# A change to a kernel

A Trainium2 kernel in Tile. Each change is traced through the code before it is run; then its result is given, and at the end why.

## The inputs

From the reference program:

~~~python
D_MODEL = 1024
BATCH = 1
SEQ = 2048
DEPTH = 2
N_A = DEPTH // 2
N_B = DEPTH - N_A
PLE_DIM = 256
EPS = 1e-6
ROPE_THETA = 10000.0
A_HEADS = 4
A_DQK = 128
A_DV = 256
A_QK = A_HEADS * A_DQK
A_VW = A_HEADS * A_DV
A_CONV = 4
A_CHUNK = 64
A_COLS = 2 * A_QK + 3 * A_VW + 2 * A_HEADS
B_KV_HEADS = 4
B_HD = 128
DILATED_GROUPS = ((128, 1), (512, 4), (2048, 16))
B_GROUPS = len(DILATED_GROUPS)
B_QW = B_GROUPS * B_KV_HEADS * B_HD
B_VW = B_KV_HEADS * B_HD
B_COLS = B_QW + B_VW
Q_BLOCK = 128
kernel_name = "yoco_mlstm_dilated_swa_ple"
_drawn_inputs = setup_inputs
def setup_inputs(seed: int = 0) -> dict:
    key = jax.random.key(seed)
    ks = jax.random.split(key, 24)
    nrm = jax.random.normal
    f32 = jnp.float32
    x = nrm(ks[0], (BATCH, SEQ, D_MODEL), f32)
    p = nrm(ks[1], (DEPTH, BATCH, SEQ, PLE_DIM), f32)
    norm_a = 1.0 + 0.05 * nrm(ks[2], (N_A, D_MODEL), f32)
    w_in_a = nrm(ks[3], (N_A, D_MODEL, A_COLS), f32) * D_MODEL ** -0.5
    conv_a = nrm(ks[4], (N_A, A_CONV, 2 * A_QK), f32) * A_CONV ** -0.5
    b_i = 0.1 * nrm(ks[5], (N_A, A_HEADS), f32)
    b_f = jnp.linspace(3.0, 6.0, A_HEADS, dtype=f32)[None, :] + 0.1 * nrm(ks[6], (N_A, A_HEADS), f32)
    b_gate_a = jnp.concatenate([b_i, b_f], axis=-1)
    hnorm_a = 1.0 + 0.05 * nrm(ks[7], (N_A, A_VW), f32)
    w_out_a = nrm(ks[8], (N_A, A_VW, D_MODEL), f32) * A_VW ** -0.5
    norm_kv = 1.0 + 0.05 * nrm(ks[9], (D_MODEL,), f32)
    w_kv = nrm(ks[10], (D_MODEL, 2 * B_VW), f32) * D_MODEL ** -0.5
    knorm = 1.0 + 0.05 * nrm(ks[11], (B_HD,), f32)
    norm_b = 1.0 + 0.05 * nrm(ks[12], (N_B, D_MODEL), f32)
    w_in_b = nrm(ks[13], (N_B, D_MODEL, B_COLS), f32) * D_MODEL ** -0.5
    qnorm_b = 1.0 + 0.05 * nrm(ks[14], (N_B, B_HD), f32)
    w_out_b = nrm(ks[15], (N_B, B_VW, D_MODEL), f32) * B_VW ** -0.5
    ple_norm = 1.0 + 0.05 * nrm(ks[16], (DEPTH, D_MODEL), f32)
    w_ple_gate = nrm(ks[17], (DEPTH, D_MODEL, D_MODEL), f32) * D_MODEL ** -0.5
    w_ple = nrm(ks[18], (DEPTH, PLE_DIM, D_MODEL), f32) * PLE_DIM ** -0.5
    return {"x": x, "p": p, "norm_a": norm_a, "w_in_a": w_in_a, "conv_a": conv_a,
            "b_gate_a": b_gate_a, "hnorm_a": hnorm_a, "w_out_a": w_out_a,
            "norm_kv": norm_kv, "w_kv": w_kv, "knorm": knorm,
            "norm_b": norm_b, "w_in_b": w_in_b, "qnorm_b": qnorm_b, "w_out_b": w_out_b,
            "ple_norm": ple_norm, "w_ple_gate": w_ple_gate, "w_ple": w_ple}
def setup_inputs(seed=0):
    import zlib
    import numpy as np
    out = dict(_drawn_inputs(seed))
    spreads = {}
    factors = {'norm_kv': 8.0, 'knorm': 8.0, 'norm_b': 8.0, 'qnorm_b': 8.0, 'ple_norm': 5.356}
    for name, (base, spread) in spreads.items():
        noise = np.random.default_rng([zlib.crc32(name.encode()), seed]).standard_normal(out[name].shape)
        drawn = base * np.exp(spread * noise) if base else spread * noise
        out[name] = __import__('jax').numpy.asarray(drawn.astype(out[name].dtype))
    for name, factor in factors.items():
        out[name] = (out[name] * factor).astype(out[name].dtype)
    return out
~~~

## The kernel

This version passes the check below.

~~~python
from contextlib import ExitStack
import concourse.bass as bass
import concourse.tile as tile
from concourse import bass_utils, mybir
from concourse.masks import make_identity
from concourse._compat import with_exitstack
F32 = mybir.dt.float32
F32R = mybir.dt.float32r
BF16 = mybir.dt.bfloat16
AF = mybir.ActivationFunctionType
ALU = mybir.AluOpType
P = 128
SEQ = 2048
DM = 1024
T = 512
NT = T // P
NG = SEQ // T
KD = DM // P
NH = 4
DV = 256
EPS = 1e-6
ZN = 344
BIG = 1.0e30
PRE = 400
EVAC = 40
EVZ = 60
Y0 = 3
Z1, Z2 = 6, 7
SL = 7
W0 = 4
NL = 2
EX = 3
HO = {0: (6,), 1: (7, 2), 2: (3,), 3: (4,), 4: (5,)}
BK = 4
R1, R2 = 4, 6
N1, N2 = 1, 6
WARM = 24
@with_exitstack
def trunk_kernel(ctx: ExitStack, tc: tile.TileContext, I: dict, O: dict, upto: int = 9):
    nc = tc.nc
    out = O["out"]
    const = ctx.enter_context(tc.tile_pool(name="const", bufs=1))
    dram = ctx.enter_context(tc.tile_pool(name="dram", bufs=1, space=bass.MemoryType.DRAM))
    psum = ctx.enter_context(tc.tile_pool(name="psum", bufs=8, space=bass.MemoryType.PSUM))
    wp = ctx.enter_context(tc.tile_pool(name="wp", bufs=1))
    xp = ctx.enter_context(tc.tile_pool(name="xp", bufs=12))
    tm = ctx.enter_context(tc.tile_pool(name="tm", bufs=2))
    sm = ctx.enter_context(tc.tile_pool(name="sm", bufs=2))
    def bank():
        return psum.tile([P, 512], F32, name="bank", tag="bank")
    ident = const.tile([P, P], F32, name="ident")
    make_identity(nc, ident)
    ones = const.tile([P, P], F32, name="ones")
    nc.vector.memset(ones, 1.0)
    onesr = const.tile([P, P], F32R, name="onesr")
    nc.vector.tensor_copy(onesr, ones)
    mhalf = const.tile([P, 4], F32, name="mhalf")
    nc.vector.memset(mhalf, -0.5)
    gam = const.tile([P, 6, KD], F32, name="gam")
    ready = {}
    with tc.high_priority(offset=2 * PRE):
        nc.scalar.dma_start(gam, I["gam"])
        warm = const.tile([P, 4], F32, name="warm")
        nc.scalar.activation(warm, mhalf, AF.Tanh)
        wb = bank()
        for _ in range(WARM):
            nc.tensor.matmul(wb[:, 0:P], onesr, onesr, start=True, stop=True)
    def constants():
        nc.sync.dma_start(convw, I["conv"])
        nc.sync.dma_start(bgate, I["bgate"].broadcast_to([P, 8]))
        nc.sync.dma_start(qkg, I["qkg"].broadcast_to([P, 2 * P]).rearrange("p (a d) -> p a d", a=2))
        nc.sync.dma_start(masks, I["masks"])
    G_A, G_H, G_KV, G_B, G_P = 0, 1, 2, 3, 4
    convw = const.tile([P, KD, 4], F32, name="convw")
    bgate = const.tile([P, 8], F32, name="bgate")
    qkg = const.tile([P, 2, P], F32, name="qkg")
    masks = const.tile([P, 3, P], F32, name="masks")
    def scratch(name, shape):
        return O[name] if name in O else dram.tile(shape, F32, name=name)
    h2d = scratch("h2d", [NG, KD, P, T])
    kd = scratch("kd", [SEQ, 512])
    vd = scratch("vd", [SEQ, 512])
    qd = scratch("qd", [SEQ, 1536])
    zd = scratch("zd", [SEQ, 512])
    o1d = scratch("o1d", [SEQ, 520])
    o2d = scratch("o2d", [SEQ, 520])
    rowd = dram.tile([NG * NT, NH, 2, P], F32, name="rowd")
    def split(dst_h, dst_l, src, scale):
        nc.scalar.mul(dst_h, src, scale)
        if isinstance(scale, float) and scale == 1.0:
            nc.vector.tensor_tensor(dst_l, src, dst_h.bitcast(F32), op=ALU.subtract)
        else:
            nc.vector.scalar_tensor_tensor(
                dst_l, src, scale, dst_h.bitcast(F32), op0=ALU.mult, op1=ALU.subtract)
    def raw_piece(src, n):
        raw = wp.tile([P, n], F32, name="wraw", tag="wraw", bufs=5)
        nc.sync.dma_start(raw, src)
        return raw
    side = []
    def pump():
        while side:
            try:
                next(side[0])
                return
            except StopIteration:
                side.pop(0)
    def drain():
        while side:
            pump()
    def weights(src, n, scale):
        raw = raw_piece(src, n)
        wh = wp.tile([P, n], F32R, name="wh", tag="wh", bufs=5)
        wl = wp.tile([P, n], F32R, name="wl", tag="wl", bufs=5)
        split(wh, wl, raw, scale)
        return wh, wl
    def by_tile(src, n, X, scale):
        W = []
        for k in range(len(X)):
            with tc.high_priority(offset=PRE):
                W.append(weights(src[k], n, scale))
        acc = []
        for i in range(NT):
            acc.append(bank())
            cs = slice(i * P, (i + 1) * P)
            for k, ((wh, wl), (xh, xl)) in enumerate(zip(W, X)):
                for j, (w, x) in enumerate(((wh, xh), (wl, xh), (wh, xl))):
                    nc.tensor.matmul(acc[i], w[:, cs], x, start=k + j == 0, stop=k == len(X) - 1 and j == 2)
        return acc
    def project(src, n, nk, X, feat, scale=None, hooks={}, order=None):
        acc = [bank() for _ in range(NT)]
        order = order or range(nk)
        for step, k in enumerate(order):
            xh, xl = X[k]
            sc = 1.0 if scale is None else scale if isinstance(scale, float) else scale[:, k:k + 1]
            if k in ready:
                wh, wl = ready.pop(k)
            else:
                with tc.high_priority(offset=PRE):
                    wh, wl = weights(src[k], n, sc)
            for i in range(NT):
                cs = slice(i * P, (i + 1) * P)
                for j, (w, x) in enumerate(((wh, xh), (wl, xh), (wh, xl))):
                    first = step == 0 and j == 0
                    last = step == nk - 1 and j == 2
                    if feat:
                        nc.tensor.matmul(acc[i], w[:, cs], x, start=first, stop=last)
                    else:
                        nc.tensor.matmul(acc[i][:, :n], x[:, cs], w, start=first, stop=last)
            if step in hooks:
                hooks[step]()
            pump()
        return acc
    def new_x():
        return (xp.tile([P, T], F32R, name="xh", tag="xh"), xp.tile([P, T], F32R, name="xl", tag="xl"))
    def transposed(tiles, ks, scale, X):
        for k in ks:
            tp = bank()
            for t in range(NT):
                nc.tensor.transpose(tp[:, t * P:(t + 1) * P], tiles[t][:, k * P:(k + 1) * P], ident)
            X[k] = new_x()
            split(*X[k], tp, scale[:, k:k + 1] if scale is not None else 1.0)
    def rsqrt(dst, src, mul, n):
        t = sm.tile([P, 4], F32, name="rsq", tag="rsq", bufs=4)
        nc.vector.tensor_scalar(t[:, :n], src, mul, EPS, op0=ALU.mult, op1=ALU.add)
        nc.gpsimd.tensor_tensor(dst, t[:, :n], mhalf[:, :n], op=ALU.pow)
    def sumsq(dst, src):
        jk = sm.tile([P, 512], BF16, name="jk", tag="jk", bufs=1)
        n = src.shape[-1]
        nc.scalar.activation(jk[:, :n], src, AF.Square, accum_out=dst)
    def pj(n=512):
        return sm.tile([P, n], F32, name="pj", tag="pj", bufs=8)
    def squares(acc, k, src, eng=nc.gpsimd):
        if k == 0:
            nc.scalar.activation(acc, src, AF.Square)
        else:
            sq = sm.tile([P, T], F32, name="sq", tag="sq", bufs=2)
            nc.scalar.activation(sq, src, AF.Square)
            eng.tensor_tensor(acc, acc, sq, op=ALU.add)
    def new_acc():
        return sm.tile([P, T], F32, name="acc", tag="acc", bufs=2)
    def token_rstd(acc):
        ps = bank()
        for t in range(NT):
            nc.tensor.matmul(ps[:, t:t + 1], acc[:, t * P:(t + 1) * P], ones[:, 0:1], start=True, stop=True)
        r = sm.tile([P, NT], F32, name="rst", tag="rst", bufs=4)
        rsqrt(r, ps[:, 0:NT], 1.0 / DM, NT)
        return r
    def spread(rst):
        rh = sm.tile([P, NT], F32R, name="rh", tag="rh", bufs=2)
        rl = sm.tile([P, NT], F32, name="rl", tag="rl", bufs=2)
        nc.vector.tensor_copy(rh, rst)
        nc.vector.tensor_tensor(rl, rst, rh.bitcast(F32), op=ALU.subtract)
        parts = []
        for r in (rh.bitcast(F32), rl):
            dg = sm.tile([P, NT, P], F32R, name="dg", tag="sq", bufs=2)
            nc.vector.tensor_tensor(dg, ident.unsqueeze(1).broadcast_to([P, NT, P]),
                                    r.unsqueeze(2).broadcast_to([P, NT, P]), op=ALU.mult)
            parts.append(dg)
        return parts
    def row_rstd(parts, tag="rb"):
        ps = bank()
        for j, dg in enumerate(parts):
            nc.tensor.matmul(ps, onesr, dg.rearrange("p t s -> p (t s)"), start=j == 0, stop=j == 1)
        rb = sm.tile([P, T], F32, name="rb", tag=tag, bufs=1)
        nc.scalar.copy(rb, ps)
        return rb
    def rstd_hooks(st, sq, k0, k1, tag="rb"):
        def first():
            st["r"] = token_rstd(sq)
            st["d"] = spread(st["r"])
        return {k0: first, k1: lambda: st.update(rb=row_rstd(st["d"], tag))}
    def tok(g):
        return slice(g * T, (g + 1) * T)
    def mix_out(src, nk, X, res, l, order=None, hooks={}):
        h = tm.tile([P, KD, T], F32, name="h", tag="v", bufs=1)
        for k in range(KD):
            nc.sync.dma_start(h[:, k], res[k])
        sq = new_acc()
        X2 = []
        for grp in range(2):
            acc = project(src[grp], 512, nk, X, True, order=order, hooks=hooks if grp == 0 else {})
            with tc.high_priority(offset=EVAC):
                for i in range(NT):
                    k = grp * NT + i
                    nc.vector.tensor_tensor(h[:, k], acc[i], h[:, k], op=ALU.add)
                    X2.append(new_x())
                    split(*X2[k], h[:, k], gam[:, G_P + l, k:k + 1])
                    squares(sq, k, h[:, k])
        return h, X2, sq
    def ple(l, g, h, X, sq, done, hooks1={}):
        pT = []
        for k in range(2):
            with tc.high_priority(offset=PRE):
                praw = raw_piece(I["pT"][l, g, k], T)
                pT.append(new_x())
                split(*pT[k], praw, 1.0)
        st = {}
        hooks = rstd_hooks(st, sq, R1, R2)
        for grp in range(2):
            acc = project(I["w_pg"][l, grp], 512, 8, X, True, hooks=hooks1 if grp else hooks)
            rb = st["rb"]
            ths = []
            with tc.high_priority(offset=EVAC):
                for i in range(NT):
                    th = pj()
                    nc.vector.tensor_tensor(th, acc[i], rb, op=ALU.mult)
                    nc.scalar.activation(th, th, AF.Tanh, scale=0.5)
                    ths.append(th)
            if (l, g, grp) == (1, NG - 1, 1):
                acc = by_tile(I["w_p"][l, grp], 512, pT, 0.5)
            else:
                acc = project(I["w_p"][l, grp], 512, 2, pT, True, 0.5)
            with tc.high_priority(offset=EVAC):
                for i in range(NT):
                    k = grp * NT + i
                    nc.vector.scalar_tensor_tensor(ths[i], ths[i], 1.0, acc[i], op0=ALU.add, op1=ALU.mult)
                    nc.vector.tensor_tensor(h[:, k], h[:, k], ths[i], op=ALU.add)
                    done(k, h[:, k])
    pa = ExitStack()
    ap = pa.enter_context(tc.tile_pool(name="ap", bufs=1))
    tail = ap.tile([P, KD, 3], F32, name="tail")
    nc.vector.memset(tail, 0.0)
    cstate = ap.tile([P, NH, DV + 1], F32, name="cstate")
    nc.vector.memset(cstate, 0.0)
    mcar = ap.tile([NH, 1], F32, name="mcar")
    nc.vector.memset(mcar, 0.0)
    CQK = 0.25 * P ** -0.5
    ahead = {}
    def norms(g):
        sq = new_acc()
        for k in range(KD):
            raw = wp.tile([P, T], F32, name="xraw", tag="xraw", bufs=2)
            nc.sync.dma_start(raw, I["xT"][g, k])
            squares(sq, k, raw)
        ahead[g] = st = {}
        return rstd_hooks(st, sq, N1, N2, "rba")
    def a_in(g):
        X = []
        if g == 0:
            sq = new_acc()
        for k in range(KD):
            with tc.high_priority(offset=PRE):
                raw = raw_piece(I["xT"][g, k], T)
                X.append(new_x())
                split(*X[k], raw, gam[:, G_A, k:k + 1])
                if g == 0 and k < W0:
                    ready[k] = weights(I["w_q"][k], 512, 1.0)
                if g == 0:
                    squares(sq, k, raw, nc.vector)
        if g == 0:
            constants()
        if g:
            st, hooks = ahead.pop(g), {}
        else:
            st = {}
            hooks = rstd_hooks(st, sq, 5, 7)
        qk = ap.tile([P, 2 * NH, T], F32, name="qk", tag="qk", bufs=1)
        for s, seg in enumerate(("q", "k")):
            acc = project(I["w_" + seg], 512, 8, X, True, hooks=hooks if s == 0 else {})
            rst, rb = st["r"], st["rb"]
            us = []
            with tc.high_priority(offset=EVAC):
                for i in range(NH):
                    ct = s * NH + i
                    u = pj(T + 3)
                    us.append(u)
                    nc.gpsimd.tensor_copy(u[:, 0:3], tail[:, ct])
                    nc.vector.tensor_tensor(u[:, 3:], acc[i], rb, op=ALU.mult)
                    nc.gpsimd.tensor_copy(tail[:, ct], u[:, T:])
            for i in range(NH):
                ct = s * NH + i
                u = us[i]
                cv = pj()
                nc.scalar.mul(cv, u[:, 0:T], convw[:, ct, 0:1])
                for j in range(1, 4):
                    nc.vector.scalar_tensor_tensor(
                        cv, u[:, j:j + T], convw[:, ct, j:j + 1], cv, op0=ALU.mult, op1=ALU.add)
                nc.scalar.activation(u[:, 0:T], cv, AF.Tanh, scale=0.5)
                nc.vector.scalar_tensor_tensor(qk[:, ct], u[:, 0:T], 1.0, cv, op0=ALU.add, op1=ALU.mult)
        half = sm.tile([P, NT], F32, name="halfa", tag="halfa", bufs=2)
        nc.vector.tensor_scalar_mul(half, rst, 0.5)
        z = ap.tile([P, NT, DM], F32, name="z", tag="z", bufs=1)
        ga = sm.tile([P, NT, 8], F32, name="ga", tag="ga", bufs=2)
        def zproj(grp, hooks={}):
            acc = project(I["w_z"][grp], ZN, 8, X, False, hooks=hooks)
            w = ZN if grp < 2 else ZN - 8
            c0 = grp * ZN
            with tc.high_priority(offset=EVZ):
                for t in range(NT):
                    nc.scalar.activation(z[:, t, c0:c0 + w], acc[t][:, :w], AF.Tanh, scale=half[:, t:t + 1])
                    nc.vector.scalar_tensor_tensor(
                        z[:, t, c0:c0 + w], z[:, t, c0:c0 + w], 1.0, acc[t][:, :w], op0=ALU.add, op1=ALU.mult)
                    if grp == 2:
                        nc.vector.scalar_tensor_tensor(
                            ga[:, t], acc[t][:, w:ZN], rst[:, t:t + 1], bgate, op0=ALU.mult, op1=ALU.add)
        zproj(2)
        log_forget(ga)
        pre = []
        side.append(iter(range(Y0)))
        side.extend(mlstm_pre(pre, qk, t, g * NT + t, ga[:, t]) for t in range(NT))
        v = tm.tile([P, NT, NH, DV + 1], F32, name="v", tag="v", bufs=1)
        nc.vector.memset(v[:, :, :, DV:], 1.0)
        for grp in range(2):
            acc = project(I["w_v"][grp], 512, 8, X, False)
            with tc.high_priority(offset=EVAC):
                for t in range(NT):
                    nc.scalar.mul(v[:, t, 2 * grp:2 * grp + 2, 0:DV],
                                  acc[t].rearrange("p (h d) -> p h d", h=2), rst[:, t:t + 1])
        o = ap.tile([P, NT, DM], F32, name="o", tag="qk", bufs=1)
        nx = norms(g + 1) if g + 1 < NG else {}
        def times(t, c0, c1):
            nc.vector.tensor_tensor(z[:, t, c0:c1], z[:, t, c0:c1], o[:, t, c0:c1], op=ALU.mult)
        def seq(hp):
            side.extend(mlstm(pre[t], v[:, t], o[:, t], rst[:, t:t + 1], hp,
                              lambda t=t: times(t, 2 * ZN, DM), NT * hp + t < SL) for t in range(NT))
        for grp in range(2):
            if grp == 1:
                drain()
                seq(0)
                seq(1)
            acc = project(I["w_o"][grp], 512, 8, X, False)
            cs = slice(grp * 512, grp * 512 + 512)
            with tc.high_priority(offset=EVAC):
                for t in range(NT):
                    nc.scalar.activation(o[:, t, cs], acc[t], AF.Tanh, scale=half[:, t:t + 1])
                    nc.gpsimd.tensor_scalar_add(o[:, t, cs], o[:, t, cs], 1.0)
        zproj(0, nx)
        for t in range(NT):
            times(t, 0, ZN)
        Y = {}
        def turn(*ks):
            transposed([z[:, t] for t in range(NT)], ks, gam[:, G_H], Y)
        zproj(1, {Z1: lambda: turn(0), Z2: lambda: turn(1)})
        drain()
        for t in range(NT):
            times(t, ZN, 2 * ZN)
        return Y, turn
    def log_forget(ga):
        f = ga[:, :, 4:8]
        def st(name):
            return sm.tile([P, NT, NH], F32, name=name, tag=name, bufs=1)
        e, s, s2, pl = st("ge"), st("gs"), st("gs2"), st("gp")
        nc.vector.scalar_tensor_tensor(e, f, -1.0, f, op0=ALU.mult, op1=ALU.max)
        nc.scalar.activation(e, e, AF.Exp, scale=-1.0)
        nc.vector.tensor_scalar_add(s, e, 2.0)
        nc.vector.reciprocal(s, s)
        nc.vector.tensor_tensor(s, s, e, op=ALU.mult)
        nc.vector.tensor_tensor(s2, s, s, op=ALU.mult)
        nc.vector.tensor_scalar_mul(pl, s2, 1.0 / 17.0)
        for n in (15, 13, 11, 9, 7, 5, 3):
            nc.vector.scalar_tensor_tensor(pl, pl, 1.0 / n, s2, op0=ALU.add, op1=ALU.mult)
        nc.vector.scalar_tensor_tensor(pl, pl, 1.0, s, op0=ALU.add, op1=ALU.mult)
        nc.vector.tensor_scalar_min(f, f, 0.0)
        nc.vector.scalar_tensor_tensor(f, pl, -2.0, f, op0=ALU.mult, op1=ALU.add)
    def ml():
        return ap.tile([P, NH, P], F32, name="ml", tag="ml", bufs=13)
    def mlstm_pre(pre, qk, t, n, ga):
        ts_ = slice(t * P, (t + 1) * P)
        pg = bank()
        nc.tensor.transpose(pg[0:NH, 0:P], ga[:, 0:4], ident)
        nc.tensor.transpose(pg[0:NH, P:2 * P], ga[:, 4:8], ident)
        def rt(name):
            return ap.tile([NH, P], F32, name=name, tag=name, bufs=1)
        b, a, wr, gr = rt("rb_"), rt("ra_"), rt("rw_"), rt("rg_")
        rows = ap.tile([NH, 2, P], F32, name="rows", tag="rows", bufs=1)
        A, IR = rows[:, 0], rows[:, 1]
        nc.vector.tensor_tensor_scan(b, ones[0:NH], pg[0:NH, P:2 * P], 0.0, op0=ALU.mult, op1=ALU.add)
        nc.vector.tensor_tensor(a, pg[0:NH, 0:P], b, op=ALU.subtract)
        nc.vector.tensor_tensor_scan(A, ones[0:NH], a, mcar, op0=ALU.mult, op1=ALU.max)
        nc.vector.tensor_scalar(IR, A, mcar, None, op0=ALU.subtract)
        nc.scalar.activation(IR, IR, AF.Exp, scale=-1.0)
        nc.sync.dma_start(rowd[n], rows)
        br = ap.tile([P, NH, 2, P], F32, name="br", tag="br", bufs=1)
        nc.sync.dma_start(br.rearrange("p h a s -> p (h a s)"),
                          rowd[n:n + 1].rearrange("n h a s -> n (h a s)").broadcast_to([P, NH * 2 * P]))
        nc.vector.tensor_scalar(wr, a, A[:, P - 1:P], None, op0=ALU.subtract)
        nc.scalar.activation(wr, wr, AF.Exp)
        nc.vector.tensor_tensor(gr, A, b, op=ALU.add)
        nc.vector.tensor_copy(mcar, gr[:, P - 1:P])
        nc.vector.tensor_scalar_max(gr, gr, -88.0)
        nc.scalar.activation(gr, gr, AF.Exp, scale=-1.0)
        yield
        yield
        cp = bank()
        for j, r in enumerate((a, wr, gr)):
            nc.tensor.transpose(cp[:, j * NH:(j + 1) * NH], r, ident[0:NH, 0:NH])
        cols = sm.tile([P, 3, NH], F32, name="cols", tag="cols", bufs=5)
        nc.vector.tensor_copy(cols, cp[:, :3 * NH].rearrange("p (n h) -> p n h", n=3))
        AB, IB = br[:, :, 0], br[:, :, 1]
        kp = bank()
        for h in range(NH):
            nc.tensor.transpose(kp[:, h * P:(h + 1) * P], qk[:, NH + h, ts_], ident)
        kt = ml()
        nc.vector.scalar_tensor_tensor(
            kt, kp.rearrange("p (h s) -> p h s", h=NH), CQK,
            cols[:, 1].unsqueeze(2).broadcast_to([P, NH, P]), op0=ALU.mult, op1=ALU.mult)
        yield
        ed = ml()
        for h in range(NH):
            nc.vector.scalar_tensor_tensor(
                ed[:, h], AB[:, h], cols[:, 0, h:h + 1], masks[:, 2], op0=ALU.subtract, op1=ALU.max)
        nc.scalar.activation(ed, ed, AF.Exp, scale=-1.0)
        qi = ml()
        nc.gpsimd.tensor_tensor(qi, qk[:, 0:NH, ts_], IB, op=ALU.mult)
        dec = sm.tile([P, NH], F32, name="dec", tag="dec", bufs=5)
        nc.gpsimd.tensor_copy(dec, IB[:, :, P - 1])
        sp = bank()
        for h in range(NH):
            nc.tensor.matmul(sp[:, h * P:(h + 1) * P], qk[:, NH + h, ts_], qk[:, h, ts_], start=True, stop=True)
        wt = ml()
        nc.vector.scalar_tensor_tensor(
            wt, sp.rearrange("p (h s) -> p h s", h=NH), CQK, ed, op0=ALU.mult, op1=ALU.mult)
        pre.append((wt, qi, kt, dec, cols))
        yield
    def mlstm(pre, v, o, rst, hp, done, slack):
        wt, qi, kt, dec, cols = pre
        dn = sm.tile([P, NH], F32, name="dn", tag="dn", bufs=2)
        ss = sm.tile([P, 2], F32, name="ssm", tag="ssm", bufs=2)
        for h in (2 * hp, 2 * hp + 1):
            np_ = bank()
            nc.tensor.matmul(np_[:, :DV + 1], wt[:, h], v[:, h], start=True, stop=False)
            nc.tensor.matmul(np_[:, :DV + 1], qi[:, h], cstate[:, h], start=False, stop=True)
            up = bank()
            nc.tensor.matmul(up[:, :DV + 1], kt[:, h], v[:, h], start=True, stop=True)
            nc.vector.scalar_tensor_tensor(
                cstate[:, h], cstate[:, h], dec[:, h:h + 1], up[:, :DV + 1], op0=ALU.mult, op1=ALU.add)
            nc.scalar.activation(dn[:, h:h + 1], np_[:, DV:DV + 1], AF.Abs)
            nc.vector.tensor_tensor(dn[:, h:h + 1], dn[:, h:h + 1], cols[:, 2, h:h + 1], op=ALU.max)
            nc.vector.reciprocal(dn[:, h:h + 1], dn[:, h:h + 1])
            hc = slice(h * DV, (h + 1) * DV)
            nc.vector.scalar_tensor_tensor(
                o[:, hc], np_[:, 0:DV], dn[:, h:h + 1], o[:, hc], op0=ALU.mult, op1=ALU.mult)
            sumsq(ss[:, h - 2 * hp:h - 2 * hp + 1], o[:, hc])
            if h == 2 * hp:
                yield
        rr = sm.tile([P, 2], F32, name="rr", tag="rr", bufs=4)
        rsqrt(rr, ss, 0.25 / DV, 2)
        yield
        nc.vector.tensor_scalar(rr, rr, rst, 0.25, op0=ALU.mult, op1=ALU.mult)
        for h in (2 * hp, 2 * hp + 1):
            hc = slice(h * DV, (h + 1) * DV)
            nc.vector.tensor_scalar(o[:, hc], o[:, hc], rr[:, h - 2 * hp:h - 2 * hp + 1], None, op0=ALU.mult)
        if hp:
            done()
        if slack:
            yield
    def a_out(g, X, turn):
        hooks = {s: lambda k=k: turn(*k) for s, k in HO.items()}
        h, X, sq = mix_out(I["w_out_a"], 8, X, I["xT"][g], 0, (0, 1, 6, 7, 2, 3, 4, 5), hooks)
        sq2 = new_acc()
        X2 = []
        def done(k, hk):
            X2.append(new_x())
            split(*X2[k], hk, 1.0)
            squares(sq2, k, hk)
            nc.sync.dma_start(h2d[g, k], hk)
        ple(0, g, h, X, sq, done)
        return X2, sq2
    def rope_table(g, t, which):
        n = g * NT + t
        cst = sm.tile([P, P], F32, name="cst", tag="cst", bufs=2)
        nc.sync.dma_start(cst, I["cs"][n * P:(n + 1) * P, :])
        tab = sm.tile([P, 2, 2, 64], F32, name="tab", tag=f"tab{which}", bufs=NT)
        q = qkg[:, which].rearrange("p (a d) -> p a d", a=2)
        c, s = cst[:, 0:64], cst[:, 64:128]
        for a in range(2):
            nc.gpsimd.tensor_tensor(tab[:, 0, a], q[:, a], c, op=ALU.mult)
            nc.gpsimd.tensor_tensor(tab[:, 1, a], q[:, 1 - a], s, op=ALU.mult)
        nc.gpsimd.tensor_scalar_mul(tab[:, 1, 0], tab[:, 1, 0], -1.0)
        return tab
    def b_in(g, X, sq, late=lambda: None):
        def rows(t):
            return slice(g * T + t * P, g * T + (t + 1) * P)
        def normrope(acc, t, which, scale, dst, tab):
            q4 = acc.rearrange("p (h a d) -> p h a d", h=NH, a=2)
            ob, tt = pj(), pj()
            t4 = tt.rearrange("p (h a d) -> p h a d", h=NH, a=2)
            for a in range(2):
                nc.vector.tensor_tensor(
                    t4[:, :, a], q4[:, :, 1 - a], tab[:, 1:2, a].broadcast_to([P, NH, 64]), op=ALU.mult)
            o3 = ob.rearrange("p (h c) -> p h c", h=NH)
            nc.vector.tensor_tensor(
                o3, acc.rearrange("p (h c) -> p h c", h=NH),
                tab[:, 0:1].rearrange("p b a d -> p b (a d)").broadcast_to([P, NH, P]), op=ALU.mult)
            ss = sm.tile([P, NH], F32, name="ssb", tag="ssb", bufs=4)
            for hh in range(NH):
                sumsq(ss[:, hh:hh + 1], acc[:, hh * P:(hh + 1) * P])
            nc.vector.tensor_tensor(ob, ob, tt, op=ALU.add)
            nc.gpsimd.tensor_scalar(ss, ss, r2[:, t:t + 1], EPS, op0=ALU.mult, op1=ALU.add)
            rq = sm.tile([P, NH], F32, name="rq", tag="rq", bufs=4)
            nc.gpsimd.tensor_tensor(rq, ss, mhalf, op=ALU.pow)
            nc.gpsimd.tensor_scalar(rq, rq, rst[:, t:t + 1], scale, op0=ALU.mult, op1=ALU.mult)
            nc.gpsimd.tensor_tensor(o3, o3, rq.unsqueeze(2).broadcast_to([P, NH, P]), op=ALU.mult)
            nc.sync.dma_start(dst, ob)
        tabk = [rope_table(g, t, 0) for t in range(NT)]
        st = {}
        acc = project(I["w_kv"][0], 512, 8, X, False, gam[:, G_KV], hooks={5: lambda: st.update(r=token_rstd(sq))})
        rst = st["r"]
        half = sm.tile([P, NT], F32, name="halfb", tag="halfb", bufs=2)
        nc.vector.tensor_scalar_mul(half, rst, 0.5)
        r2 = sm.tile([P, NT], F32, name="r2", tag="r2", bufs=2)
        nc.vector.scalar_tensor_tensor(r2, rst, 1.0 / P, rst, op0=ALU.mult, op1=ALU.mult)
        with tc.high_priority(offset=EVAC):
            for t in range(NT):
                normrope(acc[t], t, 0, 1.0, kd[rows(t), :], tabk[t])
        acc = project(I["w_kv"][1], 512, 8, X, False, gam[:, G_KV])
        with tc.high_priority(offset=EVAC):
            for t in range(NT):
                b = pj()
                nc.scalar.mul(b, acc[t], rst[:, t:t + 1])
                nc.sync.dma_start(vd[rows(t), :], b)
        tabs = [rope_table(g, t, 1) for t in range(NT)]
        def queries(grp):
            acc = project(I["w_in_b"][grp], 512, 8, X, False, gam[:, G_B])
            with tc.high_priority(offset=EVAC):
                for t in range(NT):
                    normrope(acc[t], t, 1, P ** -0.5, qd[rows(t), grp * 512:(grp + 1) * 512], tabs[t])
        queries(2)
        late()
        queries(1)
        queries(0)
        acc = project(I["w_in_b"][3], 512, 8, X, False, gam[:, G_B])
        with tc.high_priority(offset=EVAC):
            for t in range(NT):
                zr, th = pj(), pj()
                nc.scalar.mul(zr, acc[t], half[:, t:t + 1])
                nc.scalar.activation(th, acc[t], AF.Tanh, scale=half[:, t:t + 1])
                nc.vector.scalar_tensor_tensor(th, th, 1.0, zr, op0=ALU.add, op1=ALU.mult)
                nc.sync.dma_start(zd[rows(t), :], th)
    for g in range(NG - 1):
        b_in(g, *a_out(g, *a_in(g)))
    X, sq = a_out(NG - 1, *a_in(NG - 1))
    pa.close()
    bp = ctx.enter_context(tc.tile_pool(name="bp", bufs=2))
    def strided(d, r, res, b, c0=0, c1=512):
        return d[b * P * r:(b + 1) * P * r, c0:c1].rearrange("(i r) c -> r i c", r=r)[res]
    def load(d, r, res, b, name, bufs, c0=0):
        t = bp.tile([P, 512], F32, name=name, tag=name, bufs=bufs)
        nc.sync.dma_start(t, strided(d, r, res, b, c0, c0 + 512))
        return t
    def turned(src, name, bufs, copy):
        tp = bank()
        for h in range(NH):
            nc.tensor.transpose(tp[:, h * P:(h + 1) * P], src[:, h * P:(h + 1) * P], ident)
        t = bp.tile([P, 512], F32, name=name, tag=name, bufs=bufs)
        copy(t, tp)
        return t
    def attend(grp, r, res, b, kv, prev, finish, mdtag="md"):
        kr = load(kd, r, res, b, "kr", 2)
        qr = load(qd, r, res, b, "qr", 2, grp * 512)
        if prev == "load":
            kp = load(kd, r, res, b - 1, "kr", 2)
        yield
        kv["k"] = turned(kr, "kT", 4, nc.scalar.copy)
        qT = turned(qr, "qT", 2, nc.vector.tensor_copy)
        if prev == "load":
            prev = {"k": turned(kp, "kT", 4, nc.scalar.copy), "v": load(vd, r, res, b - 1, "vt", 5)}
        kv["v"] = load(vd, r, res, b, "vt", 5)
        yield
        kvs = ([prev] if prev else []) + [kv]
        nk = len(kvs)
        n = nk * P
        mk = masks[:, 2 - nk:2].rearrange("p a k -> p (a k)")
        md = bp.tile([P, 8], F32, name="md", tag=mdtag, bufs=4)
        nm = bp.tile([P, NH], F32, name="nm", tag="nm", bufs=2)
        prs = []
        for hp in range(2):
            h0 = 2 * hp
            sp = bank()
            for hh in range(2):
                hs = slice((h0 + hh) * P, (h0 + hh + 1) * P)
                for j in range(nk):
                    nc.tensor.matmul(sp[:, hh * n + j * P:hh * n + (j + 1) * P], qT[:, hs], kvs[j]["k"][:, hs],
                                     start=True, stop=True)
            pr = bp.tile([P, 2, 2 * P], F32, name="pr", tag="pr", bufs=4)
            prs.append(pr)
            for hh in range(2):
                h = h0 + hh
                nc.vector.tensor_tensor_reduce(
                    out=pr[:, hh, :n], in0=sp[:, hh * n:(hh + 1) * n], in1=mk,
                    scale=1.0, scalar=-3.0e38, op0=ALU.add, op1=ALU.max, accum_out=md[:, h:h + 1])
            nc.vector.tensor_scalar_mul(nm[:, h0:h0 + 2], md[:, h0:h0 + 2], -1.0)
            for hh in range(2):
                h = h0 + hh
                nc.scalar.activation(pr[:, hh, :n], pr[:, hh, :n], AF.Exp, bias=nm[:, h:h + 1],
                                     accum_out=md[:, 4 + h:5 + h])
        yield
        pTs = []
        for hp in range(2):
            tp = bank()
            for hh in range(2):
                for j in range(nk):
                    nc.tensor.transpose(tp[:, hh * n + j * P:hh * n + (j + 1) * P],
                                        prs[hp][:, hh, j * P:(j + 1) * P], ident)
            pT = bp.tile([P, 512], F32, name="pT", tag="pT", bufs=4)
            pTs.append(pT)
            (nc.scalar.copy if hp else nc.vector.tensor_copy)(pT[:, :2 * n], tp[:, :2 * n])
        yield
        op = bank()
        for h in range(NH):
            hs = slice(h * P, (h + 1) * P)
            c0 = (h % 2) * n
            for j in range(nk):
                nc.tensor.matmul(op[:, hs], pTs[h // 2][:, c0 + j * P:c0 + (j + 1) * P], kvs[j]["v"][:, hs],
                                 start=j == 0, stop=j == nk - 1)
        finish(op, md)
        yield
    def spill(od, r, res, b):
        def go(op, md):
            ot = bp.tile([P, 520], F32, name="ot", tag="ot", bufs=1)
            nc.scalar.copy(ot[:, 0:512], op)
            nc.vector.tensor_copy(ot[:, 512:], md)
            nc.sync.dma_start(strided(od, r, res, b, 0, 520), ot)
        return go
    def new_y():
        return bp.tile([P, 512], F32, name="y", tag="y", bufs=6)
    def combine(n, y=None):
        rows = slice(n * P, (n + 1) * P)
        def go(op, md):
            mix(*loads(), op, md)
        def loads():
            oo = bp.tile([P, 2, 520], F32, name="oo", tag="oo", bufs=2)
            nc.sync.dma_start(oo[:, 0], o1d[rows, :])
            nc.sync.dma_start(oo[:, 1], o2d[rows, :])
            zt = bp.tile([P, 512], F32, name="zt", tag="zt", bufs=1)
            nc.sync.dma_start(zt, zd[rows, :])
            return oo, zt
        def mix(oo, zt, op, md, y=y):
            if y is None:
                y = ys.setdefault(n // NT, {})[n % NT] = new_y()
            mm = bp.tile([P, NH], F32, name="mm", tag="mm", bufs=2)
            nc.vector.tensor_tensor(mm, oo[:, 0, 512:516], oo[:, 1, 512:516], op=ALU.max)
            nc.vector.tensor_tensor(mm, mm, md[:, 0:4], op=ALU.max)
            ee = bp.tile([P, 3, NH], F32, name="ee", tag="ee", bufs=2)
            nc.vector.tensor_tensor(ee[:, 0], md[:, 0:4], mm, op=ALU.subtract)
            nc.vector.tensor_tensor(
                ee[:, 1:3], oo[:, :, 512:516], mm.unsqueeze(1).broadcast_to([P, 2, NH]), op=ALU.subtract)
            nc.scalar.activation(ee, ee, AF.Exp)
            dd = bp.tile([P, 3, NH], F32, name="dd", tag="dd", bufs=2)
            nc.vector.tensor_tensor(dd[:, 0], ee[:, 0], md[:, 4:8], op=ALU.mult)
            nc.vector.tensor_tensor(dd[:, 1:3], ee[:, 1:3], oo[:, :, 516:520], op=ALU.mult)
            nc.vector.tensor_tensor(dd[:, 0], dd[:, 0], dd[:, 1], op=ALU.add)
            nc.vector.tensor_tensor(dd[:, 0], dd[:, 0], dd[:, 2], op=ALU.add)
            nc.vector.reciprocal(dd[:, 0], dd[:, 0])
            nc.vector.tensor_tensor(ee, ee, dd[:, 0:1].broadcast_to([P, 3, NH]), op=ALU.mult)
            for h in range(NH):
                hs = slice(h * P, (h + 1) * P)
                nc.scalar.mul(y[:, hs], op[:, hs], ee[:, 0, h:h + 1])
                for j in range(2):
                    nc.vector.scalar_tensor_tensor(
                        y[:, hs], oo[:, j, hs], ee[:, 1 + j, h:h + 1], y[:, hs], op0=ALU.mult, op1=ALU.add)
            nc.gpsimd.tensor_tensor(y, y, zt, op=ALU.mult)
            done0.append(n)
        return go, loads, mix
    def keep(y, held):
        def go(op, md):
            nc.scalar.copy(y, op)
            held.append(md)
        return go
    def held_back(n, y, held):
        _, loads, mix = combine(n, y)
        t = loads()
        yield
        mix(*t, y, held[0])
        yield
    def staged(units):
        live = []
        units = list(units)
        while units or live:
            for u in list(live):
                try:
                    next(u)
                except StopIteration:
                    live.remove(u)
            if units:
                live.append(units.pop(0)())
                next(live[-1])
            yield
    def group1(blocks, kvs):
        return [lambda res=res, b=b: attend(
            1, 4, res, b, kvs.setdefault((res, b), {}),
            None if b == 0 else kvs.get((res, b - 1)) or "load", spill(o1d, 4, res, b))
            for res in range(4) for b in blocks]
    def group2():
        return [lambda res=res: attend(2, 16, res, 0, {}, None, spill(o2d, 16, res, 0)) for res in range(16)]
    near, ys, done0 = {}, {}, []
    def group0(g):
        if g == 0:
            ys[0] = [new_y() for _ in range(NT)]
        return [lambda t=t, n=g * NT + t: attend(
            0, 1, 0, n, near.setdefault(n, {}), near.get(n - 1) if n != NT else "load",
            keep(ys[0][t], held[t]) if g == 0 else combine(n)[0],
            "md0" if g == 0 else "md") for t in range(NT)]
    held = [[] for _ in range(NT)]
    first = group1(range(3), {}) + group0(0)
    side.append(staged(first[:-NL]))
    last = [lambda t=t: held_back(t, ys[0][t], held[t]) for t in range(NT)]
    def tailed():
        return group2() + group1((3,), {}) + last + group0(1)
    b_in(NG - 1, X, sq, lambda: side.append(staged(first[-NL:] + tailed())))
    def turn(g, X, k):
        while len(done0) < (g + 1) * NT:
            pump()
        transposed(ys[g], (k,), None, X)
    Y = {}
    while len(done0) < NT:
        pump()
    for _ in range(EX):
        pump()
    for k in range(4):
        turn(0, Y, k)
    for g in range(NG):
        hooks = {}
        X = Y
        if g + 1 < NG:
            if g:
                side.append(staged(group0(g + 1)))
            Y = {}
            hooks = {BK + k: lambda k=k: turn(g + 1, Y, k) for k in range(4)}
        h, X, sq = mix_out(I["w_out_b"], 4, X, h2d[g], 1)
        ple(1, g, h, X, sq, lambda k, hk, g=g: nc.sync.dma_start(out[g, k], hk), hooks)
def layout(inputs):
    import numpy as np
    f = {k: np.asarray(v) for k, v in inputs.items()}
    d = {}
    x = f["x"].reshape(SEQ, DM)
    d["xT"] = np.ascontiguousarray(
        x.reshape(NG, T, KD, P).transpose(0, 2, 3, 1))
    p = f["p"].reshape(2, NG, T, 2, P)
    d["pT"] = np.ascontiguousarray(p.transpose(0, 1, 3, 4, 2))
    def pieces(w, n):
        k, c = w.shape
        return np.ascontiguousarray(w.reshape(k // P, P, c // n, n).transpose(2, 0, 1, 3))
    wa = f["w_in_a"][0]
    d["w_q"] = pieces(wa[:, 0:512], 512)[0]
    d["w_k"] = pieces(wa[:, 512:1024], 512)[0]
    d["w_v"] = pieces(wa[:, 1024:2048], 512)
    d["w_o"] = pieces(wa[:, 2048:3072], 512)
    d["w_z"] = pieces(wa[:, 3072:4104], ZN)
    d["w_out_a"] = pieces(f["w_out_a"][0], 512)
    d["w_pg"] = np.stack([pieces(f["w_ple_gate"][l], 512) for l in range(2)])
    d["w_p"] = np.stack([pieces(f["w_ple"][l], 512) for l in range(2)])
    d["w_kv"] = pieces(f["w_kv"], 512)
    d["w_in_b"] = pieces(f["w_in_b"][0], 512)
    d["w_out_b"] = pieces(f["w_out_b"][0], 512)
    g = np.stack([f["norm_a"][0], f["hnorm_a"][0], f["norm_kv"], f["norm_b"][0], f["ple_norm"][0], f["ple_norm"][1]])
    d["gam"] = np.ascontiguousarray(g.reshape(6, KD, P).transpose(2, 0, 1))
    d["conv"] = np.ascontiguousarray(f["conv_a"][0].reshape(4, KD, P).transpose(2, 1, 0))
    d["bgate"] = np.ascontiguousarray(f["b_gate_a"][0].reshape(1, 8))
    d["qkg"] = np.concatenate([f["knorm"], f["qnorm_b"][0]]).reshape(1, 2 * P)
    inv = (10000.0 ** (-np.arange(0, P, 2) / P)).astype(np.float32)
    ang = np.arange(SEQ, dtype=np.float32)[:, None] * inv[None, :]
    d["cs"] = np.concatenate([np.cos(ang), np.sin(ang)], axis=1)
    i, j = np.arange(P)[:, None], np.arange(P)[None, :]
    m = np.zeros((P, 3, P), np.float32)
    m[:, 0] = np.where(j >= i, 0.0, -BIG)
    m[:, 1] = np.where(j <= i, 0.0, -BIG)
    m[:, 2] = np.where(i <= j, 0.0, BIG)
    d["masks"] = m
    return d
def kernel(**inputs):
    import concourse.bacc as _bacc
    import concourse.tile as _tile
    from concourse import mybir as _mybir
    from concourse.bass_utils import run_bass_kernel_spmd as _run
    nc = _bacc.Bacc("TRN2", target_bir_lowering=False, num_devices=1, dynamic_dma_scratch_size=1024)
    d = layout(inputs)
    arrays = {f"in_{k}": v for k, v in d.items()}
    args = {k: nc.dram_tensor(f"in_{k}", v.shape, _mybir.dt.from_np(v.dtype), kind="ExternalInput").ap()
            for k, v in d.items()}
    o = nc.dram_tensor("out_0", (NG, KD, P, T), _mybir.dt.float32, kind="ExternalOutput").ap()
    with _tile.TileContext(nc) as tc:
        trunk_kernel(tc, args, {"out": o})
    r = _run(nc, [arrays], core_ids=[0])
    return r.results[0]["out_0"].transpose(0, 3, 1, 2).reshape(1, SEQ, DM)
~~~

## The check

Each version is built for the chip and then run in the instruction-level simulator with its race detector on. The run must end, and the outputs must be finite and agree with the reference within bounds. A version can fail by a data race, a semaphore race, a deadlock, NaN or inf, wrong values, a read of memory that it has not written, or a refusal by the build. The simulator fills memory that was never written with NaN and refuses most reads of bytes that still belong to an earlier tile. Tile gives a tile its slot at its first write; tiles of one tag take their slots in the order in which the code first writes them, while other ready work may be reordered; a deadlock over slots is found when the kernel is built. The race detector takes semaphore waits and drains, with what follows from them, as order. Queue order serves between TensorE's matmuls and transposes, except in the row-tile case below; on another engine it does not order a compute instruction's write after an earlier compute instruction's read, whatever the distance. It also counts as data races, when nothing orders them, two engines on one PSUM bank and 32-partition quadrant, reads included; two matmuls from different row tiles of one tiling mode into one bank and quadrant; and two Pool instructions in which different Q7 cores both read or both write the same 16 partitions, the cores being counted from each operand's start partition. A wait on an engine's compute instruction covers its earlier compute instructions. Most reads of SBUF or PSUM bytes last written under another tensor's name are refused, padding included.

## Change 1, to the kernel above

~~~diff
--- before.py
+++ after.py
@@ -484,9 +484,10 @@
             done()
         if slack:
             yield
-    def a_out(g, X, turn):
+    def a_out(g, X, turn, between=lambda: None):
         hooks = {s: lambda k=k: turn(*k) for s, k in HO.items()}
         h, X, sq = mix_out(I["w_out_a"], 8, X, I["xT"][g], 0, (0, 1, 6, 7, 2, 3, 4, 5), hooks)
+        between()
         sq2 = new_acc()
         X2 = []
         def done(k, hk):
@@ -526,20 +527,30 @@
             for hh in range(NH):
                 sumsq(ss[:, hh:hh + 1], acc[:, hh * P:(hh + 1) * P])
             nc.vector.tensor_tensor(ob, ob, tt, op=ALU.add)
-            nc.gpsimd.tensor_scalar(ss, ss, r2[:, t:t + 1], EPS, op0=ALU.mult, op1=ALU.add)
+            nc.gpsimd.tensor_scalar(ss, ss, st["r2"][:, t:t + 1], EPS, op0=ALU.mult, op1=ALU.add)
             rq = sm.tile([P, NH], F32, name="rq", tag="rq", bufs=4)
             nc.gpsimd.tensor_tensor(rq, ss, mhalf, op=ALU.pow)
-            nc.gpsimd.tensor_scalar(rq, rq, rst[:, t:t + 1], scale, op0=ALU.mult, op1=ALU.mult)
+            nc.gpsimd.tensor_scalar(rq, rq, st["r"][:, t:t + 1], scale, op0=ALU.mult, op1=ALU.mult)
             nc.gpsimd.tensor_tensor(o3, o3, rq.unsqueeze(2).broadcast_to([P, NH, P]), op=ALU.mult)
             nc.sync.dma_start(dst, ob)
+        tabs = [rope_table(g, t, 1) for t in range(NT)]
+        def queries(grp, hooks={}):
+            acc = project(I["w_in_b"][grp], 512, 8, X, False, gam[:, G_B], hooks=hooks)
+            if hooks:
+                settle()
+            with tc.high_priority(offset=EVAC):
+                for t in range(NT):
+                    normrope(acc[t], t, 1, P ** -0.5, qd[rows(t), grp * 512:(grp + 1) * 512], tabs[t])
+        st = {}
+        def settle():
+            st["half"] = sm.tile([P, NT], F32, name="halfb", tag="halfb", bufs=2)
+            nc.vector.tensor_scalar_mul(st["half"], st["r"], 0.5)
+            st["r2"] = sm.tile([P, NT], F32, name="r2", tag="r2", bufs=2)
+            nc.vector.scalar_tensor_tensor(st["r2"], st["r"], 1.0 / P, st["r"], op0=ALU.mult, op1=ALU.mult)
+        queries(2, {5: lambda: st.update(r=token_rstd(sq))})
+        rst, half = st["r"], st["half"]
         tabk = [rope_table(g, t, 0) for t in range(NT)]
-        st = {}
-        acc = project(I["w_kv"][0], 512, 8, X, False, gam[:, G_KV], hooks={5: lambda: st.update(r=token_rstd(sq))})
-        rst = st["r"]
-        half = sm.tile([P, NT], F32, name="halfb", tag="halfb", bufs=2)
-        nc.vector.tensor_scalar_mul(half, rst, 0.5)
-        r2 = sm.tile([P, NT], F32, name="r2", tag="r2", bufs=2)
-        nc.vector.scalar_tensor_tensor(r2, rst, 1.0 / P, rst, op0=ALU.mult, op1=ALU.mult)
+        acc = project(I["w_kv"][0], 512, 8, X, False, gam[:, G_KV])
         with tc.high_priority(offset=EVAC):
             for t in range(NT):
                 normrope(acc[t], t, 0, 1.0, kd[rows(t), :], tabk[t])
@@ -549,13 +560,6 @@
                 b = pj()
                 nc.scalar.mul(b, acc[t], rst[:, t:t + 1])
                 nc.sync.dma_start(vd[rows(t), :], b)
-        tabs = [rope_table(g, t, 1) for t in range(NT)]
-        def queries(grp):
-            acc = project(I["w_in_b"][grp], 512, 8, X, False, gam[:, G_B])
-            with tc.high_priority(offset=EVAC):
-                for t in range(NT):
-                    normrope(acc[t], t, 1, P ** -0.5, qd[rows(t), grp * 512:(grp + 1) * 512], tabs[t])
-        queries(2)
         late()
         queries(1)
         queries(0)
@@ -569,9 +573,7 @@
                 nc.sync.dma_start(zd[rows(t), :], th)
     for g in range(NG - 1):
         b_in(g, *a_out(g, *a_in(g)))
-    X, sq = a_out(NG - 1, *a_in(NG - 1))
-    pa.close()
-    bp = ctx.enter_context(tc.tile_pool(name="bp", bufs=2))
+    bp = None
     def strided(d, r, res, b, c0=0, c1=512):
         return d[b * P * r:(b + 1) * P * r, c0:c1].rearrange("(i r) c -> r i c", r=r)[res]
     def load(d, r, res, b, name, bufs, c0=0):
@@ -653,7 +655,7 @@
             nc.sync.dma_start(strided(od, r, res, b, 0, 520), ot)
         return go
     def new_y():
-        return bp.tile([P, 512], F32, name="y", tag="y", bufs=6)
+        return bp.tile([P, 512], F32, name="y", tag="y", bufs=8)
     def combine(n, y=None):
         rows = slice(n * P, (n + 1) * P)
         def go(op, md):
@@ -724,20 +726,27 @@
     def group2():
         return [lambda res=res: attend(2, 16, res, 0, {}, None, spill(o2d, 16, res, 0)) for res in range(16)]
     near, ys, done0 = {}, {}, []
-    def group0(g):
-        if g == 0:
-            ys[0] = [new_y() for _ in range(NT)]
+    held = {}
+    def group0(g, kept):
+        if kept:
+            ys[g] = [new_y() for _ in range(NT)]
         return [lambda t=t, n=g * NT + t: attend(
-            0, 1, 0, n, near.setdefault(n, {}), near.get(n - 1) if n != NT else "load",
-            keep(ys[0][t], held[t]) if g == 0 else combine(n)[0],
-            "md0" if g == 0 else "md") for t in range(NT)]
-    held = [[] for _ in range(NT)]
-    first = group1(range(3), {}) + group0(0)
-    side.append(staged(first[:-NL]))
-    last = [lambda t=t: held_back(t, ys[0][t], held[t]) for t in range(NT)]
-    def tailed():
-        return group2() + group1((3,), {}) + last + group0(1)
-    b_in(NG - 1, X, sq, lambda: side.append(staged(first[-NL:] + tailed())))
+            0, 1, 0, n, near.setdefault(n, {}), near.get(n - 1) if n != 2 * NT else "load",
+            keep(ys[g][t], held.setdefault(n, [])) if kept else combine(n)[0],
+            f"md{g}" if kept else "md") for t in range(NT)]
+    def combined(g):
+        return [lambda t=t, n=g * NT + t: held_back(n, ys[g][t], held[n]) for t in range(NT)]
+    rest = []
+    def begin():
+        nonlocal bp
+        pa.close()
+        bp = ctx.enter_context(tc.tile_pool(name="bp", bufs=2))
+        units = group1(range(3), {}) + group0(0, True) + group0(1, True)
+        rest.extend(units[-NL:])
+        side.append(staged(units[:-NL]))
+    X, sq = a_out(NG - 1, *a_in(NG - 1), begin)
+    b_in(NG - 1, X, sq, lambda: side.append(staged(
+        rest + group2() + combined(0) + combined(1) + group1((3,), {}) + group0(2, False))))
     def turn(g, X, k):
         while len(done0) < (g + 1) * NT:
             pump()
@@ -753,8 +762,8 @@
         hooks = {}
         X = Y
         if g + 1 < NG:
-            if g:
-                side.append(staged(group0(g + 1)))
+            if g == 1:
+                side.append(staged(group0(3, False)))
             Y = {}
             hooks = {BK + k: lambda k=k: turn(g + 1, Y, k) for k in range(4)}
         h, X, sq = mix_out(I["w_out_b"], 4, X, h2d[g], 1)
~~~

### Trace

**Step 1. The hunks.**
- `a_out` gains `between`, called after `mix_out` and before `ple`. It touches pools `ap` and `bp` and the list `side`.
- `normrope` reads `st["r2"]` and `st["r"]`. `queries` and `settle` move up, and `queries(2)` runs before both `w_kv` projections. Tags `halfb`, `r2`, `tab0`, `tab1`.
- The old `tabs`, `queries` and `queries(2)` after `vd` are removed.
- `bp = None`; `begin` later closes `pa` and opens `bp`.
- Tag `y` goes from 6 to 8 slots.
- `group0(g, kept)` keeps blocks 0 to 7, adds tag `md1`, and moves the `"load"` case to n = 8.
- The tail list becomes `rest + group2() + combined(0) + combined(1) + group1((3,), {}) + group0(2, False)`.
- `group0(3, False)` is appended at g = 1.

**Step 2. Does anything use `ap` after `pa.close()`?** `begin` runs after `mix_out` for g = 3. The last readers of `z` are the `turn` hooks inside that `mix_out`, and `a_in` ended with `drain()`. `ple` uses `h` (pool `tm`), `xp`, `wp` and `sm`. `nonlocal bp` binds the pool before any unit runs, because units run only inside `pump`. No later `ap` access appears.

**Step 3. Are the statistics written before `normrope` reads them?** In `queries(2, {5: ...})` the hook at step 5 sets `st["r"]`. After the project, `settle()` writes `st["half"]` and `st["r2"]`, and only then does `normrope` run. Later calls have empty hooks and reuse them. `rst, half = st["r"], st["half"]` comes after `queries(2)`. The Pool operands stay in SBUF. Closed.

**Step 4. Space, since `bp` grows by 4 KiB.** Bytes per partition:
- const about 4480; wp 3·10240 + 4096 = 34816; xp 49152; tm 16448.
- sm: pj 16640, sq 4096, acc 4096, rb and rba 4096, tab0 and tab1 8192, cst 1024, jk 1024, small tags about 2080, giving about 41248.
- bp: kr 4096, qr 4096, kT 8192, qT 4096, vt 10240, pr 8192, pT 8192, ot 2080, y 16384, oo 8320, zt 2048, small tags about 768, giving about 76704.

The sum is about 222848. The active size is 229376, and the kernel asks for a DMA scratch of only 1024. About 5.5 KB remain, so it fits.

**Step 5. Do the early units read rows already written?** `begin` starts `group1(range(3), {})`, rows 0 to 1535, and `group0` for n = 0 to 7, rows 0 to 1023. Those rows of `kd`, `vd` and `qd` came from `b_in(0)` to `b_in(2)`. There are 18 units, about 23 pumps. `ple` gives 20 pumps and `b_in` gives 24 before `late()`, so they finish before `rest`. The link from n = 5 to n = 6 crosses that boundary: `near.get(5)` holds a filled dict, and no other unit takes a `kT` or `vt` slot between.

**Step 6. Slots of `y`, `md`, PSUM.** Eight `y` tiles cover n = 0 to 7. The ninth, for n = 8, waits for the transposes of `ys[0]`, which depend on nothing from n = 8. `md0` and `md1` have four slots each for four tiles each. In `ple` the four accumulators leave four banks rotating; each attend bank is freed by its own readers, which do not wait for `rb`. No cycle found.

**Step 7. Does `group1((3,))` read `qd` too early?** It needs columns 512 to 1023 of rows 1536 on, written by `queries(1)` after `late()`. In the tail list it starts at index 2 + 16 + 4 + 4 = 26, thus at pump 27. `queries(1)`, `queries(0)` and the `w_in_b[3]` projection supply 24 pumps, so its loads follow those writes. `group2` reads columns from 1024 on, written by `queries(2)`. Closed.

**Step 8. Does `combined(0)` read `o2d` after it is filled?** `staged` first advances every live unit, then starts one: `live.append(units.pop(0)())`, `next(live[-1])`. A unit of index i starts at pump i+1. `attend` reaches `finish(op, md)` on its fifth `next`, at pump i+5.

`rest` has indices 0 and 1. `group2` res 0 is index 2: start at pump 3, spill at pump 7. Res 8 is index 10: spill at pump 15. Res 12 is index 14: spill at pump 19. Res 13, 14 and 15 spill at pumps 20, 21 and 22.

`combined(0)` t = 0 is index 18 and starts at pump 19. Its first `next` runs `t = loads()`, which issues `nc.sync.dma_start(oo[:, 1], o2d[rows, :])` with rows 0 to 127. `spill(o2d, 16, res, 0)` writes rows res, res+16, ..., so rows 13, 14, 15, 29, 30, 31 and so on are unwritten at that point.
- t = 1 at pump 20: res 13 spills first in that pump; 14 and 15 are missing.
- t = 2 at pump 21: res 15 is missing.
- t = 3 at pump 22: res 15 spills first; complete.
- `combined(1)` starts at pump 23; complete.

**Step 9. Can a dependency rescue the read?** Dependencies follow the order of tracing. The load is traced before the spills of res 13 to 15, so those later writes are ordered after the read, not before it. In the old list the four units of `group1((3,), {})` stood between `group2()` and `last`, so `last` began at index 22, pump 23, one pump after the spill of res 15. The new list drops that gap. A leftover generator ahead in `side` would shift all these pumps equally.

**Step 10. What do the bytes hold?** `o2d` is `dram.tile(...)`, since only `out` is in `O`, and nothing else writes it. The missing rows are never-written memory, filled with NaN. `mix` uses `oo[:, 1, 512:516]` in the maximum and the exponentials and `oo[:, 1, 516:520]` in the sum, so `y` and the output for those tokens depend on the missing rows.

**Step 11. Remaining places.** `zd` and `o1d` rows 0 to 1023 are written before. `done0` reaches 8 before `turn(1)`; `group0(2)` and `group0(3)` supply 12 and 16. n = 12 finds `near[11]`, since its lambda runs later.

**Step 12. Weighing.** No build refusal or slot cycle was found. The certain fault is the load of `o2d` at pumps 19 to 21, before residues 13 to 15 are spilled. It is a properly ordered read of memory not yet written, so no race is expected. The forecast is a read of never-written memory; its other face would be a NaN report.

Verdict before the run: it reads memory that it has not written, or goes out of bounds (chance of passing: 3 in 100).

### Result

The version produced NaN or inf.

~~~text
NonfiniteError: o2d_125 has 12480 nan elements, 18.75%
~~~

## Trying a fix

Steps 8 to 10 found it. The 12480 NaN elements are 24 rows of 520, and 18.75% of 128 rows: residues 13 to 15, missing from `o2d` at `combined(0)` t = 0. The four `group1((3,), {})` units must again separate `group2()` from `combined(0)`.

~~~diff
--- before.py
+++ after.py
@@ -747,5 +747,5 @@
     X, sq = a_out(NG - 1, *a_in(NG - 1), begin)
     b_in(NG - 1, X, sq, lambda: side.append(staged(
-        rest + group2() + combined(0) + combined(1) + group1((3,), {}) + group0(2, False))))
+        rest + group2() + group1((3,), {}) + combined(0) + combined(1) + group0(2, False))))
     def turn(g, X, k):
         while len(done0) < (g + 1) * NT:
~~~

`combined(0)` moves to index 22 and starts at pump 23, after residue 15 spills at pump 22. `group1((3,), {})` starts at pump 19, while `queries(1)` has stored its rows after pump 8. Block n = 8 takes its `y` tile at pump 35, after the transposes of `ys[0]`. Space is unchanged. The remaining risk is a slot cycle or a race that the NaN stop hid. Chance of passing: 88 in 100.

The patched version passed the check.

The run confirms that the load of `o2d` now follows all spills and that no slot cycle or race was hidden; the patched version was not run on a chip. The patch cures the fault. It gives up the early place of `combined(0)`: its last two loads now fall after the 24 pumps of `b_in`. "must again separate" is too strong: three pumps of delay would do, since residue 15 spills first at pump 22.

## Why change 1 failed

Tile orders accesses to a DRAM tile as they are traced: a load traced before a write is not made to wait for it. In `staged` stage s of the unit at index i is traced at pump i + s. A consumer's `loads()` must therefore come no earlier than the pump in which the last producer reaches `finish`, and after it within that pump.

For `o2d` the passing kernel kept to this only through the four `group1((3,), {})` units before `last`.

A chip would be harmed too: nothing in the code writes those rows before the load, so blocks 0 to 2 would mix in whatever DRAM held.

The trace in hindsight. Steps 8 and 9 decided it and hold: the pump count gives the three missing residues, and the protecting gap is named correctly. Step 10 foresaw the NaN fill. Step 12 and the verdict put a refused read of unwritten memory first; the run reported the NaN, which step 12 had given as the other face. The space total of step 4 recounts to 222848. The pass of the patched version, which also keeps eight `y` slots and the moved `queries(2)`, leaves no deadlock or refusal in those parts in the simulator. No second fault was named, and no step rested on left-out lines.

To carry over. When units of a software pipeline are reordered, recount at which pump the last producer finishes and at which the first consumer issues its load; a block of unrelated units between them may be the only gap that puts the DRAM writes first.
